# Moving the post-MLA normalisation of x (y = x · rstd) from the Vector engine to the Scalar engine at the boundary between the two blocks

A Trainium2 kernel in raw Bass, reviewed for correctness before it was run.

## The reference

~~~python
import jax, jax.numpy as jnp
from jax import lax
import numpy as np
D_MODEL = 2048
BATCH = 1
SEQ = 256
DEPTH = 2
CHUNK = 64
N_MIXERS = 2
N_A = (DEPTH + N_MIXERS - 1) // N_MIXERS
N_B = DEPTH // N_MIXERS
NORM_EPS = 1e-6
SGU_BLOCK = 128
SGU_WIDTH = 2 * D_MODEL
SGU_GROUPS = 16
SGU_GROUP_DIM = SGU_WIDTH // SGU_GROUPS
MLA_HEADS = 16
Q_LORA_RANK = 448
KV_LORA_RANK = 512
QK_NOPE_DIM = 128
QK_ROPE_DIM = 64
V_HEAD_DIM = 128
MLA_WIDTH = MLA_HEADS * V_HEAD_DIM
ROPE_THETA = 10000.0
Q_BLOCK = 128
def rms_norm(x, g):
    xf = x.astype(jnp.float32)
    y = xf * lax.rsqrt(jnp.mean(xf * xf, axis=-1, keepdims=True) + NORM_EPS)
    return (y * g.astype(jnp.float32)).astype(x.dtype)
def layer_norm(x, g):
    xf = x.astype(jnp.float32)
    mu = jnp.mean(xf, axis=-1, keepdims=True)
    var = jnp.mean(jnp.square(xf - mu), axis=-1, keepdims=True)
    return ((xf - mu) * lax.rsqrt(var + NORM_EPS) * g.astype(jnp.float32)).astype(x.dtype)
def apply_rope(x, cos, sin):
    xf = x.astype(jnp.float32)
    x1, x2 = jnp.split(xf, 2, axis=-1)
    return jnp.concatenate([x1 * cos - x2 * sin, x1 * sin + x2 * cos], axis=-1).astype(x.dtype)
def sgu_mixer(h, w_in, norm_g, w_s, b_s, w_out):
    B, S, _ = h.shape
    u, v, z = jnp.split(h @ w_in, 3, axis=-1)
    u = jax.nn.gelu(u, approximate=False)
    v = layer_norm(jax.nn.gelu(v, approximate=False), norm_g)
    t_chunk = jnp.arange(SGU_BLOCK) // CHUNK
    mask = (t_chunk[None, :] <= t_chunk[:, None]).astype(w_s.dtype)
    w = w_s * mask[None]
    vb = v.reshape(B, S // SGU_BLOCK, SGU_BLOCK, SGU_GROUPS, SGU_GROUP_DIM)
    vm = jnp.einsum('gts,bnsgc->bntgc', w, vb) + b_s.T[:, :, None]
    y = u * vm.reshape(B, S, SGU_WIDTH) * jax.nn.silu(z)
    return y @ w_out
def chunk_causal_attention(q_nope, q_rope, k_nope, k_rope, v):
    B, S, H, _ = q_nope.shape
    nqb = S // Q_BLOCK
    scale = (QK_NOPE_DIM + QK_ROPE_DIM) ** -0.5
    k_chunk = jnp.arange(S) // CHUNK
    def to_blocks(t):
        return jnp.moveaxis(t.reshape(B, nqb, Q_BLOCK, *t.shape[2:]), 1, 0)
    def one_block(args):
        idx, qn, qr = args
        s = (jnp.einsum('bqhd,bkhd->bhqk', qn, k_nope)
             + jnp.einsum('bqhd,bkd->bhqk', qr, k_rope)).astype(jnp.float32) * scale
        q_chunk = (idx * Q_BLOCK + jnp.arange(Q_BLOCK)) // CHUNK
        mask = k_chunk[None, :] <= q_chunk[:, None]
        p = jax.nn.softmax(jnp.where(mask, s, -1e30), axis=-1).astype(v.dtype)
        return jnp.einsum('bhqk,bkhd->bqhd', p, v)
    out = lax.map(one_block, (jnp.arange(nqb), to_blocks(q_nope), to_blocks(q_rope)))
    return jnp.moveaxis(out, 0, 1).reshape(B, S, H, V_HEAD_DIM)
def mla_mixer(h, w_in, q_norm_g, kv_norm_g, w_uq, w_ukv, w_out):
    B, S, _ = h.shape
    o1 = Q_LORA_RANK
    o2 = o1 + KV_LORA_RANK
    o3 = o2 + QK_ROPE_DIM
    cq, ckv, k_rope, z = jnp.split(h @ w_in, [o1, o2, o3], axis=-1)
    q = (rms_norm(cq, q_norm_g) @ w_uq).reshape(B, S, MLA_HEADS, QK_NOPE_DIM + QK_ROPE_DIM)
    kv = (rms_norm(ckv, kv_norm_g) @ w_ukv).reshape(B, S, MLA_HEADS, QK_NOPE_DIM + V_HEAD_DIM)
    q_nope, q_rope = q[..., :QK_NOPE_DIM], q[..., QK_NOPE_DIM:]
    k_nope, v = kv[..., :QK_NOPE_DIM], kv[..., QK_NOPE_DIM:]
    pos = jnp.arange(S, dtype=jnp.float32)
    inv_freq = ROPE_THETA ** (-jnp.arange(0, QK_ROPE_DIM, 2, dtype=jnp.float32) / QK_ROPE_DIM)
    ang = pos[:, None] * inv_freq[None, :]
    cos, sin = jnp.cos(ang), jnp.sin(ang)
    q_rope = apply_rope(q_rope, cos[:, None, :], sin[:, None, :])
    k_rope = apply_rope(k_rope, cos, sin)
    o = chunk_causal_attention(q_nope, q_rope, k_nope, k_rope, v)
    y = o.reshape(B, S, MLA_WIDTH) * jax.nn.silu(z)
    return y @ w_out
def first_inputs(seed: int = 0) -> dict:
    key = jax.random.key(seed)
    ks = jax.random.split(key, 17)
    f32 = jnp.float32
    D = D_MODEL
    def nrm(k, shape, s):
        return jax.random.normal(k, shape, f32) * s
    def gain(k, shape):
        return 1.0 + 0.05 * jax.random.normal(k, shape, f32)
    mla_in_cols = Q_LORA_RANK + KV_LORA_RANK + QK_ROPE_DIM + MLA_WIDTH
    return {
        'x': nrm(ks[0], (BATCH, SEQ, D), 1.0),
        'c': nrm(ks[1], (BATCH, D), 1.0),
        'ada_w': nrm(ks[2], (DEPTH, D, 3 * D), 0.5 * D ** -0.5),
        'ada_b': nrm(ks[3], (DEPTH, 3 * D), 0.01),
        'pre_g': gain(ks[4], (DEPTH, D)),
        'post_g': gain(ks[5], (DEPTH, D)),
        'sgu_w_in': nrm(ks[6], (N_A, D, 3 * SGU_WIDTH), D ** -0.5),
        'sgu_norm_g': gain(ks[7], (N_A, SGU_WIDTH)),
        'sgu_w_s': nrm(ks[8], (N_A, SGU_GROUPS, SGU_BLOCK, SGU_BLOCK), SGU_BLOCK ** -0.5),
        'sgu_b_s': gain(ks[9], (N_A, SGU_GROUPS, SGU_BLOCK)),
        'sgu_w_out': nrm(ks[10], (N_A, SGU_WIDTH, D), SGU_WIDTH ** -0.5),
        'mla_w_in': nrm(ks[11], (N_B, D, mla_in_cols), D ** -0.5),
        'mla_q_norm_g': gain(ks[12], (N_B, Q_LORA_RANK)),
        'mla_kv_norm_g': gain(ks[13], (N_B, KV_LORA_RANK)),
        'mla_w_uq': nrm(ks[14], (N_B, Q_LORA_RANK, MLA_HEADS * (QK_NOPE_DIM + QK_ROPE_DIM)), Q_LORA_RANK ** -0.5),
        'mla_w_ukv': nrm(ks[15], (N_B, KV_LORA_RANK, MLA_HEADS * (QK_NOPE_DIM + V_HEAD_DIM)), KV_LORA_RANK ** -0.5),
        'mla_w_out': nrm(ks[16], (N_B, MLA_WIDTH, D), MLA_WIDTH ** -0.5),
    }
def first_block(x, c, ada_w, ada_b, pre_g, post_g, sgu_w_in, sgu_norm_g, sgu_w_s, sgu_b_s, sgu_w_out,
              mla_w_in, mla_q_norm_g, mla_kv_norm_g, mla_w_uq, mla_w_ukv, mla_w_out):
    cond = jax.nn.silu(c)
    for i in range(DEPTH):
        mod = cond @ ada_w[i] + ada_b[i]
        shift, scale, gate = jnp.split(mod, 3, axis=-1)
        h = rms_norm(x, pre_g[i]) * (1 + scale[:, None, :]) + shift[:, None, :]
        j = i // N_MIXERS
        if i % N_MIXERS == 0:
            y = sgu_mixer(h, sgu_w_in[j], sgu_norm_g[j], sgu_w_s[j], sgu_b_s[j], sgu_w_out[j])
        else:
            y = mla_mixer(h, mla_w_in[j], mla_q_norm_g[j], mla_kv_norm_g[j], mla_w_uq[j], mla_w_ukv[j], mla_w_out[j])
        x = x + gate[:, None, :] * rms_norm(y, post_g[i])
    return x
DEPTH_2 = 1
HG_HEADS = 8
HG_KDIM = 128
HG_VDIM = 128
HG_QF = HG_HEADS * HG_KDIM
HG_WIDTH = HG_HEADS * HG_VDIM
HG_CHUNK = 64
AT_HEADS = 16
AT_KV_HEADS = 2
AT_HEAD_DIM = 64
AT_GROUP = AT_HEADS // AT_KV_HEADS
AT_WIDTH = AT_HEADS * AT_HEAD_DIM
AT_KV_WIDTH = AT_KV_HEADS * AT_HEAD_DIM
WINDOW = 128
BLOCK = 128
D_FF = 4 * D_MODEL
EPS = 1e-6
SPLIT_SIZES = (HG_QF, HG_QF, HG_WIDTH, HG_WIDTH, AT_WIDTH, AT_KV_WIDTH, AT_KV_WIDTH, D_MODEL, D_MODEL)
D_IN = sum(SPLIT_SIZES)
def rmsnorm(x, g):
    xf = x.astype(jnp.float32)
    y = xf * lax.rsqrt(jnp.mean(xf * xf, axis=-1, keepdims=True) + EPS)
    return (y * g.astype(jnp.float32)).astype(x.dtype)
def alibi_slopes(n):
    return jnp.asarray(2.0 ** (-8.0 * (np.arange(n, dtype=np.float32) + 1.0) / n), dtype=jnp.float32)
def hgrn2(q, f_logit, i, lb):
    bsz, t_len, _ = q.shape
    n_chunks = t_len // HG_CHUNK
    c = HG_CHUNK
    lb = lb.astype(jnp.float32)
    qf = jax.nn.silu(q.astype(jnp.float32))
    fg = lb + (1.0 - lb) * jax.nn.sigmoid(f_logit.astype(jnp.float32))
    kf = 1.0 - fg
    logf = jnp.log(fg)
    def chunks(a, d):
        return a.reshape(bsz, n_chunks, c, HG_HEADS, d).transpose(0, 1, 3, 2, 4)
    q_c = chunks(qf, HG_KDIM)
    k_c = chunks(kf, HG_KDIM)
    g_c = chunks(logf, HG_KDIM)
    v_c = chunks(i.astype(jnp.float32), HG_VDIM)
    cum = jnp.cumsum(g_c, axis=3)
    ref = cum[:, :, :, c // 2 - 1:c // 2]
    a = jnp.einsum('bnhck,bnhsk->bnhcs', q_c * jnp.exp(cum - ref), k_c * jnp.exp(ref - cum))
    causal = jnp.tril(jnp.ones((c, c), dtype=bool))
    a = jnp.where(causal, a, 0.0)
    o_intra = jnp.einsum('bnhcs,bnhsv->bnhcv', a, v_c)
    last = cum[:, :, :, -1:]
    q_out = q_c * jnp.exp(cum)
    k_state = k_c * jnp.exp(last - cum)
    decay_last = jnp.exp(last[:, :, :, 0, :])
    def step(state, xs):
        qo, ks, vs, dl = xs
        o = jnp.einsum('bhck,bhkv->bhcv', qo, state)
        state = dl[..., None] * state + jnp.einsum('bhck,bhcv->bhkv', ks, vs)
        return state, o
    xs = (jnp.moveaxis(q_out, 1, 0), jnp.moveaxis(k_state, 1, 0),
          jnp.moveaxis(v_c, 1, 0), jnp.moveaxis(decay_last, 1, 0))
    s0 = jnp.zeros((bsz, HG_HEADS, HG_KDIM, HG_VDIM), jnp.float32)
    _, o_inter = lax.scan(step, s0, xs)
    o = o_intra + jnp.moveaxis(o_inter, 0, 1)
    return o.transpose(0, 1, 3, 2, 4).reshape(bsz, t_len, HG_HEADS, HG_VDIM)
def swa_sinks(q, k, v, sinks):
    bsz, t_len = q.shape[0], q.shape[1]
    nb = t_len // BLOCK
    qb = q.reshape(bsz, nb, BLOCK, AT_KV_HEADS, AT_GROUP, AT_HEAD_DIM)
    pad = jnp.zeros((bsz, BLOCK, AT_KV_HEADS, AT_HEAD_DIM), k.dtype)
    def band(a):
        ap = jnp.concatenate([pad, a], axis=1).reshape(bsz, nb + 1, BLOCK, AT_KV_HEADS, AT_HEAD_DIM)
        return jnp.concatenate([ap[:, :-1], ap[:, 1:]], axis=2)
    kb = band(k)
    vb = band(v)
    scale = AT_HEAD_DIM ** -0.5
    s = jnp.einsum('bnqhgd,bnkhd->bnhgqk', qb, kb).astype(jnp.float32) * scale
    qi = jnp.arange(BLOCK)[:, None]
    kj = jnp.arange(2 * BLOCK)[None, :]
    dist = qi + BLOCK - kj
    in_band = (dist >= 0) & (dist < WINDOW)
    blk = jnp.arange(nb)[:, None, None]
    valid = in_band[None] & ((blk > 0) | (kj[None] >= BLOCK))
    slopes = alibi_slopes(AT_HEADS)
    bias = -slopes[:, None, None] * dist.astype(jnp.float32)[None]
    s = s + bias.reshape(AT_KV_HEADS, AT_GROUP, BLOCK, 2 * BLOCK)[None, None]
    s = jnp.where(valid[None, :, None, None], s, -jnp.inf)
    sink = sinks.astype(jnp.float32).reshape(AT_KV_HEADS, AT_GROUP)[None, None, :, :, None, None]
    m = jnp.maximum(jnp.max(s, axis=-1, keepdims=True), sink)
    p = jnp.exp(s - m)
    p = p / (jnp.sum(p, axis=-1, keepdims=True) + jnp.exp(sink - m))
    o = jnp.einsum('bnhgqk,bnkhd->bnqhgd', p.astype(v.dtype), vb)
    return o.reshape(bsz, t_len, AT_WIDTH)
def second_inputs(seed: int = 0) -> dict:
    key = jax.random.key(seed)
    ks = jax.random.split(key, 14)
    f32 = jnp.float32
    L = DEPTH_2
    return {
        "x": jax.random.normal(ks[0], (BATCH, SEQ, D_MODEL), f32),
        "norm_mix": 1.0 + 0.1 * jax.random.normal(ks[1], (L, D_MODEL), f32),
        "w_in": jax.random.normal(ks[2], (L, D_MODEL, D_IN), f32) * D_MODEL ** -0.5,
        "lb_logits": 0.5 * jax.random.normal(ks[3], (L, HG_QF), f32),
        "hg_norm": 1.0 + 0.1 * jax.random.normal(ks[4], (L, HG_VDIM), f32),
        "q_norm": 1.0 + 0.1 * jax.random.normal(ks[5], (L, AT_HEAD_DIM), f32),
        "k_norm": 1.0 + 0.1 * jax.random.normal(ks[6], (L, AT_HEAD_DIM), f32),
        "sinks": 0.5 * jax.random.normal(ks[7], (L, AT_HEADS), f32),
        "w_hg_out": jax.random.normal(ks[8], (L, HG_WIDTH, D_MODEL), f32) * HG_WIDTH ** -0.5,
        "w_at_out": jax.random.normal(ks[9], (L, AT_WIDTH, D_MODEL), f32) * AT_WIDTH ** -0.5,
        "w_out": jax.random.normal(ks[10], (L, D_MODEL, D_MODEL), f32) * D_MODEL ** -0.5,
        "norm_ffn": 1.0 + 0.1 * jax.random.normal(ks[11], (L, D_MODEL), f32),
        "w_up": jax.random.normal(ks[12], (L, D_MODEL, D_FF), f32) * D_MODEL ** -0.5,
        "w_down": jax.random.normal(ks[13], (L, D_FF, D_MODEL), f32) * (0.5 * D_FF ** -0.5),
    }
def second_block(x, norm_mix, w_in, lb_logits, hg_norm, q_norm, k_norm, sinks,
              w_hg_out, w_at_out, w_out, norm_ffn, w_up, w_down):
    bsz, t_len, _ = x.shape
    lbp = jax.nn.softmax(lb_logits.astype(jnp.float32), axis=0)
    lower_bounds = jnp.cumsum(lbp, axis=0) - lbp[0:1]
    offsets = [int(v) for v in np.cumsum(SPLIT_SIZES)[:-1]]
    for l in range(DEPTH_2):
        h = rmsnorm(x, norm_mix[l])
        z = h @ w_in[l]
        hq, hf, hi, hgate, aq, ak, av, g_hg, g_at = jnp.split(z, offsets, axis=-1)
        o_hg = hgrn2(hq, hf, hi, lower_bounds[l]).astype(x.dtype)
        o_hg = rmsnorm(o_hg, hg_norm[l]) * jax.nn.silu(hgate.reshape(bsz, t_len, HG_HEADS, HG_VDIM))
        y_hg = o_hg.reshape(bsz, t_len, HG_WIDTH) @ w_hg_out[l]
        qa = rmsnorm(aq.reshape(bsz, t_len, AT_HEADS, AT_HEAD_DIM), q_norm[l])
        ka = rmsnorm(ak.reshape(bsz, t_len, AT_KV_HEADS, AT_HEAD_DIM), k_norm[l])
        va = av.reshape(bsz, t_len, AT_KV_HEADS, AT_HEAD_DIM)
        y_at = swa_sinks(qa, ka, va, sinks[l]) @ w_at_out[l]
        mixed = jax.nn.sigmoid(g_hg) * y_hg + jax.nn.sigmoid(g_at) * y_at
        x = x + mixed @ w_out[l]
        h2 = rmsnorm(x, norm_ffn[l])
        x = x + jnp.square(jax.nn.relu(h2 @ w_up[l])) @ w_down[l]
    return x
def setup_inputs(seed=0):
    out = dict(first_inputs(seed))
    for name, value in second_inputs(seed + 1).items():
        if name != "x":
            out[name + "_2"] = value
    return out
def reference(
    x, c, ada_w, ada_b, pre_g, post_g, sgu_w_in, sgu_norm_g, sgu_w_s, sgu_b_s, sgu_w_out,
    mla_w_in, mla_q_norm_g, mla_kv_norm_g, mla_w_uq, mla_w_ukv, mla_w_out, norm_mix_2, w_in_2,
    lb_logits_2, hg_norm_2, q_norm_2, k_norm_2, sinks_2, w_hg_out_2, w_at_out_2, w_out_2,
    norm_ffn_2, w_up_2, w_down_2,
):
    x = first_block(
        x, c, ada_w, ada_b, pre_g, post_g, sgu_w_in, sgu_norm_g, sgu_w_s, sgu_b_s, sgu_w_out,
        mla_w_in, mla_q_norm_g, mla_kv_norm_g, mla_w_uq, mla_w_ukv, mla_w_out,
    )
    return second_block(
        x, norm_mix_2, w_in_2, lb_logits_2, hg_norm_2, q_norm_2, k_norm_2, sinks_2, w_hg_out_2,
        w_at_out_2, w_out_2, norm_ffn_2, w_up_2, w_down_2,
    )
_drawn_inputs = setup_inputs
def setup_inputs(seed=0):
    import zlib
    import numpy as np
    out = dict(_drawn_inputs(seed))
    spreads = {}
    factors = {'ada_b': 2.765,
     'sgu_norm_g': 5.411,
     'sgu_b_s': 4.506,
     'mla_q_norm_g': 7.779,
     'mla_kv_norm_g': 3.465,
     'q_norm_2': 3.831,
     'k_norm_2': 5.216,
     'sinks_2': 27.317}
    for name, (base, spread) in spreads.items():
        noise = np.random.default_rng([zlib.crc32(name.encode()), seed]).standard_normal(out[name].shape)
        drawn = base * np.exp(spread * noise) if base else spread * noise
        out[name] = __import__('jax').numpy.asarray(drawn.astype(out[name].dtype))
    for name, factor in factors.items():
        out[name] = (out[name] * factor).astype(out[name].dtype)
    return out
~~~

## The kernel before

This version passed the check below.

Parts that the change does not touch are left out, as marked.

~~~python
from collections import namedtuple
from contextlib import ExitStack, contextmanager
import concourse.bass as bass
import numpy as np
from concourse import mybir
ALU = mybir.AluOpType
ACT = mybir.ActivationFunctionType
F32 = mybir.dt.float32
F32R = mybir.dt.float32r
BF16 = mybir.dt.bfloat16
U32 = mybir.dt.uint32
AX = mybir.AxisListType.X
P = 128
T = 2
S = 256
D = 2048
KT = D // P
W2 = 4096
NB = 512
EPS = 1e-6
RAWS = 4
CHUNKS = 4
CW = 1024
AHEAD = 3
LAND = 96
MLA_SCALE = (128 + 64) ** -0.5
NEG = -1e30
QK_HEADS = ((16, 18), (0, 8), (8, 16))
C_ID, C_TRI, C_ROPE, C_MASK, C_DIST, C_SLOPE, C_SIN, C_EVEN, C_END = 0, 128, 256, 512, 896, 1280, 1296, 1552, 1554
A_C, A_PRE, A_POST, A_MIX, A_FFN, A_KVG, A_ROWS = 0, 16, 48, 80, 96, 112, 116
B_ADA, B_BS, B_QG, B_ROWS = 0, 96, 112, 116
# ... lines 32 to 73 left out
ADA_HEAD = 8
PHASES, PHASE_W, PHASE_A, LAST_A = 4, 12, 8, 4
GROUPS, LATE = 8, 4
GROUP_AFTER = {4: 1, 14: 2, 24: 3, 36: 4, 46: 5, 58: 6, 66: 7}
SUMMED_AFTER = (3, 4, 5, 6, 8, 9, 11, 12, 14, 15, 16, 17, 19, 20, 21, 22, 25, 26, 27, 28, 29, 30, 31, 32)
U_FIRST, U_LAST = 64, 80
FIRST = PHASES * PHASE_W
MIXED, HEADS_W = 128, 137
PARTIAL = 2 * 3 * PHASE_W
STAGED = PARTIAL + 2 * 59
BEFORE_FFN = STAGED - 8 * 8
LAST_BANKS = 0
SPATIAL = (0, 4, 1, 5, 2, 6, 3, 7)
HEADS = 16
HEADS_C = 2 * HEADS_W
# ... lines 89 to 102 left out
HEAD_CHUNKS = head_chunks()
# ... lines 104 to 106 left out
PIECES = ((0, 0), (0, 1), (1, 0), (1, 1), (0, 2), (1, 2), (0, 3), (1, 3))
PAIRS = tuple((t, p) for t in range(2) for p in range(4)) + tuple((t, p) for p in range(4, 8) for t in range(2))
TILE_PAIRS = tuple((t, p) for t in range(2) for p in range(8))
# ... lines 110 to 129 left out
OPENING = opening_chunks()
SPATIAL_AFTER = tuple(next(q for q, c in enumerate(OPENING) if c.turn == 2 * PHASE_W + j and c.ends) for j in range(0, 8, 2))
XT_BANKS = (3, 4, 2, 3, 4, 4, 4, 4)
# ... lines 133 to 143 left out
OPENING_SLABS = opening_slabs()
OPENING_RAW = {slab[1]: r for r, slab in enumerate(OPENING_SLABS) if slab[0] == "w"}
# ... lines 146 to 154 left out
FFN_UNITS = tuple(("out", 0, p) for p in range(2)) + tuple((kind, c - (kind == "down"), p) for c in range(4) for kind in ("up", "down")[:1 + (0 < c < 3)] for p in range(2)) + tuple(
    ("down", 2, p) for p in range(2)) + (("down", 3, 0),) + tuple(("last", 3, b) for b in range(2, 4))
PAIR_CHUNKS = (("a", 1), ("p", 0), ("a", 0), ("p", 1), ("a", 0), ("p", 2), ("a", 1), ("p", 3), ("b", 1), ("p", 4), ("b", 0), ("p", 5), ("a", 0),
               ("q", 0), ("q", 1), ("q", 2), ("q", 3), ("q", 4), ("q", 5))
PAIR_SLABS = ("a", "p0", "b", "p1", "p2", "q0", "q1", "q2")
BLOCK_CHUNKS = tuple(("d", k) for k in range(8))
BLOCK_SLABS = ("d0", "d1", "d2", "d3")
FFN_CHUNK = 550
PAIR = len(PAIR_CHUNKS)
MIX_BANKS = ((2, 3, 0, 1, 6), (0, 1, 2, 3, 6)) * 8 + ((6, 7, 0, 1, 2),)
TURN_AFTER = (6, 10, 14, 17)
# ... lines 166 to 190 left out
FFN_LOADS, FFN_PLACES = ffn_plan()
# ... lines 192 to 199 left out
LAST_READS = last_reads()
def build(nc, d, out):
    ctx = ExitStack()
    with ctx:
        def sb(name, shape, dt=F32):
            return ctx.enter_context(nc.sbuf_tensor(name, shape, dt))
        def sem(name):
            return ctx.enter_context(nc.semaphore(name))
# ... lines 208 to 214 left out
        gate_out = nc.dram_tensor("gate_out", (2, KT, P), F32, kind="Internal").ap()
# ... lines 216 to 229 left out
        a_hi = ctx.enter_context(nc.sbuf_tensor("a_hi", [P, KT, S], F32R, align_bytes=2 * CW))
        a_lo = ctx.enter_context(nc.sbuf_tensor("a_lo", [P, KT, S], F32R, align_bytes=2 * CW))
        hi = ctx.enter_context(nc.sbuf_tensor("hi", [P, CHUNKS, CW], F32R, align_bytes=2 * CW))
        lo = ctx.enter_context(nc.sbuf_tensor("lo", [P, CHUNKS, CW], F32R, align_bytes=2 * CW))
        x = sb("x", [P, T, D])
        v = sb("v", [P, T, W2])
        with nc.sbuf_tensor("y", [P, T, D], F32) as y:
            pass
        sum_hi = ctx.enter_context(nc.sbuf_tensor("sum_hi", [P, 2, 4, S], F32R))
        sum_lo = ctx.enter_context(nc.sbuf_tensor("sum_lo", [P, 2, 4, S], F32R))
# ... lines 240 to 243 left out
        with nc.sbuf_tensor("ws", [P, 16, P], F32) as ws, nc.sbuf_tensor("wt", [P, 16, P], F32) as wt, \
                nc.sbuf_tensor("gain", [P, W2], F32) as gain:
            xt = gain[:, :].rearrange("p (k s) -> p k s", k=KT)
        with ExitStack() as over:
            def ov(name, shape):
                return over.enter_context(nc.sbuf_tensor(name, shape, F32))
# ... lines 250 to 257 left out
            h_junk = over.enter_context(nc.sbuf_tensor("h_junk", [P, T, P], BF16))
# ... lines 259 to 265 left out
        b_hi = ctx.enter_context(nc.sbuf_tensor("b_hi", [P, KT, S], F32R, align_bytes=2 * CW))
        b_lo = ctx.enter_context(nc.sbuf_tensor("b_lo", [P, KT, S], F32R, align_bytes=2 * CW))
# ... lines 268 to 290 left out
        ps = ctx.enter_context(nc.psum_tensor("ps", [P, 8, NB], F32))
# ... lines 292 to 484 left out
        def hi_planned(act, q):
# ... lines 486 to 489 left out
            act.wait_ge(chunk_used, q + 1)
            nc.scalar.activation(by_rows(hi[:, q % CHUNKS, :]), raw_piece(place), ACT.Copy).then_inc(hi_ready, 1)
        def hi_next(act, n, ahead=AHEAD):
            q = n.chunk.base + ahead
# ... lines 494 to 502 left out
            nc.scalar.activation(hi[:, q % CHUNKS, 0:width], raw[:, r % RAWS, q % 2 * CW:q % 2 * CW + width],
                                 ACT.Copy).then_inc(hi_ready, 1)
        def act_steps(act, n, k, last=False):
            for s in range(k):
                if not last or s < k - AHEAD:
                    hi_next(act, n)
                n.chunk.base += 1
        def act_result(act, n, dst, func=ACT.Copy, aset=None, width=NB, normed=False):
            act.wait_ge(chunk_used, n.chunk.at(CHUNKS))
            if normed:
                act.wait_ge(n_rstd, n.nrm.base)
            for t in range(T):
                s = n.acc.base // 2 % 2 if aset is None else aset
                if dst is None:
                    act.wait_ge(stage_free, n.stg.at(t + 1))
                to = stage[:, t, :] if dst is None else dst(t)
                nc.scalar.activation(to, ps[:, 2 * s + t, 0:width], func, scale=rstd[:, t:t + 1] if normed else 1.0).then_inc(acc_free, 1)
            n.acc.base += 2
            if dst is None:
                n.stg.base += 2
        def mla_out(act, h):
            act.wait_ge(m_pv, 1 + h + 1)
            act.wait_ge(m_rcp, h + 1)
            for t in range(T):
                nc.scalar.activation(v[:, t, D + h * P:D + (h + 1) * P], ps[:, 5, t * P:(t + 1) * P], ACT.Copy,
                                     scale=m_rec[:, t:t + 1]).then_inc(m_out, 1)
        def act_pairs(act, n, n_turns, dst, func=ACT.Copy, raws=8, last=False):
            add = dict(raw=raws, chunk=16, acc=4, stg=0 if dst else 4)
            with turns(act, n, n_turns, **add) as i:
# ... lines 532 to 577 left out
        def act_squares(act, n, src, ready=None):
            for t in range(T):
                if ready is not None:
                    act.wait_ge(x_updated, ready + t + 1)
                one = src(t)
                if n.sq.base or t:
# ... lines 584 to 586 left out
        def act_root(act, n):
            act.wait_ge(n_var, n.nrm.base + 1)
            if n.nrm.base:
                act.wait_ge(n_rstd, n.nrm.base)
            nc.scalar.activation(sd[:, :], var[:, :], ACT.Sqrt).then_inc(n_sd, 1)
            n.nrm.base += 1
        def act_split(act, n, groups, dst, w=P, scale=None, modulated=False, fresh=False, bank=4):
            for g in range(groups):
                if modulated:
                    n.kept.base += 1
                    act.wait_ge(t_kept, n.kept.base)
                    source = tf[0:w, n.tg.base % 2, :]
                else:
                    act.wait_ge(t_turned, n.tg.base + 1)
                    source = ps[0:w, bank + n.tg.base % 2, :]
                if g == 0 and not fresh:
                    act.wait_ge(chunk_used, n.chunk.base + CHUNKS)
                if scale is None:
                    ins = nc.scalar.activation(dst[0:w, 2 * g:2 * g + 2, :], source.rearrange("p (k s) -> p k s", k=2), ACT.Copy)
                else:
                    for e in range(2):
                        ins = nc.scalar.activation(dst[0:w, 2 * g + e, :], source[:, e * S:(e + 1) * S], ACT.Copy, scale=scale(2 * g + e))
                ins.then_inc(t_hi, 1)
                n.tg.base += 1
        def act_tile_root(act, n, t):
            act.wait_ge(n_var, n.nrm.base + 1)
            act.wait_ge(n_rstd, n.nrm.base)
            nc.scalar.activation(sd[:, t:t + 1], var[:, t:t + 1], ACT.Sqrt).then_inc(n_sd, 1)
            n.nrm.base += 1
        def act_tile_square(act, n, t, s):
            act.wait_ge(block_sq, n.bsq.at(1))
            act.wait_ge(n_ss, n.sq.base)
            nc.scalar.activation(tile_junk[:, 0:NB], ps[:, 2 * s + t, :], ACT.Square, accum_out=bss[:, t, 3:4]).then_inc(block_sq, 1)
            n.bsq.base += 1
        def act_gated_square(act, t, b):
            nc.scalar.activation(gated_parts[:, 2 * b + t, :], y[:, t, b * NB:(b + 1) * NB], ACT.Square,
                                 accum_out=gx[:, t, 0, b:b + 1]).then_inc(gated_sq, 1)
        def act_block_gated(act, layer, b):
            act.wait_ge(y_gated, 6 * layer + 2 * b + 2)
            if layer:
                act.wait_ge(gated_sq, 8)
            for t in range(T):
                act_gated_square(act, t, b)
        def act_pair(act, n, i, t, p, layer, rounds_only=False):
            act.wait_ge(t_turned, n.tg.base + 1)
            to = slice(t * P, (t + 1) * P)
            for e in range(0 if rounds_only else 2):
                k, bank = 2 * p + e, ps[:, 4 + i % 4, e * P:(e + 1) * P]
                if layer is None:
                    ins = nc.scalar.activation(a_hi[:, k, to], bank, ACT.Copy, scale=va[:, A_MIX + k:A_MIX + k + 1])
                else:
                    if i >= 4 and e == 0:
                        act.wait_ge(t_lo, n.tg.base - 3)
                    ins = nc.scalar.activation(turned_x[:, i % 4, e, :], bank, ACT.Identity,
                                               bias=mod[:, layer, k:k + 1], scale=hscale[:, k:k + 1])
            if layer is not None:
                if not rounds_only:
                    ins.then_inc(t_kept, 1)
                n.kept.base += 1
                act.wait_ge(t_kept, n.kept.base)
                ins = nc.scalar.activation(a_hi[:, 2 * p:2 * p + 2, to], turned_x[:, i % 4, :, :], ACT.Copy)
            ins.then_inc(t_hi, 1)
            n.tg.base += 1
        def act_mixed_pair(act, n, up=None, between=None, late=None):
            place = FFN_PLACES[n.chunk.base]
            first = n.chunk.base
            def relu(t, second):
                one = v[:, t, up + second * NB:up + (second + 1) * NB]
                nc.scalar.activation(one, one, ACT.Relu, scale=rstd[:, t:t + 1]).then_inc(up_relu, 1)
            for s in range(PAIR):
                hi_next(act, n)
                n.chunk.base += 1
                if s == 1 and late:
                    late()
                if s == 2:
                    act.wait_ge(chunk_used, CHUNKS + first + 1)
                    act.wait_ge(acc_free, n.acc.at(4))
                    nc.scalar.activation(first_kept, ps[:, MIX_BANKS[place.pair][0], :], ACT.Copy).then_inc(p1_kept, 1)
                if up is not None and s in (13, 14):
                    act.wait_ge(acc_free, n.acc.at(s - 8))
                    act.wait_ge(n_rstd, n.nrm.base)
                    relu(s - 13, 0)
                if between and s in between:
# ... lines 670 to 678 left out
        def act_sums(act, k, x_set):
            act.wait_ge(x_mixed, k)
            nc.scalar.activation(sum_hi[:, x_set, :, :], sums, ACT.Copy).then_inc(x_mixed_hi, 1)
        @block.scalar
        def _(act):
# ... lines 684 to 690 left out
            act_root(act, n)
            act.wait_ge(n_rstd, n.nrm.base)
            for c0, c1 in ((0, NB), (NB, D)):
                for t in range(T):
                    ins = nc.scalar.activation(y[:, t, c0:c1], x[:, t, c0:c1], ACT.Copy, scale=rstd[:, t:t + 1])
                ins.then_inc(n_out, 1)
            def x_turned(g):
                act.wait_ge(t_turned, g + 1)
                nc.scalar.activation(xt[:, 2 * g:2 * g + 2, :], ps[:, XT_BANKS[g], :].rearrange("p (k s) -> p k s", k=2), ACT.Copy).then_inc(xt_kept, 1)
            def modulated(g):
                act.wait_ge(scales, g + 1)
                if g >= 2:
                    act.wait_ge(t_lo, g - 1)
                for k in range(2 * g, 2 * g + 2):
                    ins = nc.scalar.activation(tf[:, g % 2, k % 2 * S:(k % 2 + 1) * S], xt[:, k, :], ACT.Identity,
                                               bias=mod[:, 0, k:k + 1], scale=hscale[:, k:k + 1])
                ins.then_inc(t_kept, 1)
                act_split(act, n, 1, a_hi[:, 2 * g:2 * g + 2, :], modulated=True, fresh=True)
            def scaled(k):
# ... lines 710 to 712 left out
                for t in range(T):
                    piece = v[:, t, g * NB:(g + 1) * NB]
                    nc.scalar.activation(piece, piece, ACT.Identity, bias=nmr[:, t:t + 1], scale=rstd[:, t:t + 1]).then_inc(ln_scaled, 1)
            def gelu(j):
                for t in range(T):
# ... lines 718 to 778 left out
            act_pairs(act, n, 2, None, ACT.Silu, raws=12)
            act_blocks_turning(act, n, a_hi, ACT.Copy, lambda b, t: y[:, t, b * NB:(b + 1) * NB], evicted=3)
            for b, banks in enumerate((0, 2, 0)):
                act_steps(act, n, 6 if b else 8)
# ... lines 783 to 827 left out
            act_steps(act, n, 6)
            act_split(act, n, 2, b_hi[:, 4:8, :], scale=lambda k: va[:, A_KVG + k:A_KVG + k + 1], fresh=True)
            act_steps(act, n, 2)
            act_result(act, n, lambda t: v[:, t, D:D + 448], width=448)
# ... lines 832 to 836 left out
            def keys_kept():
                act.wait_ge(chunk_used, n.chunk.base + 1 + CHUNKS)
                for e in range(2):
                    nc.scalar.activation(m_kn[:, e * NB:(e + 1) * NB], ps[:, e, :], ACT.Copy).then_inc(m_kn_kept, 1)
            def values_kept(g):
                act.wait_ge(m_pv, 1 + 4 * g)
                for t in range(T):
                    nc.scalar.activation(m_v[:, t, :], ps[:, t, :], ACT.Copy).then_inc(m_v_kept, 1)
            def query_kept():
                nc.scalar.activation(m_qn, ps[:, 4, 0:S], ACT.Copy).then_inc(m_qn_kept, 1)
            def exped(h):
                act.wait_ge(m_maxed, h + 1)
# ... lines 849 to 857 left out
            act_steps(act, n, 1)
            act_split(act, n, 2, b_hi, 112, scale=lambda k: vb[0:112, B_QG + k:B_QG + k + 1], fresh=True)
            act_steps(act, n, 2)
            act.wait_ge(chunk_used, n.chunk.base + CHUNKS)
# ... lines 862 to 888 left out
                    gates_kept(h // 4)
                    act_steps(act, n, 2)
            act_steps(act, n, 1)
            n.chunk.base -= 1
            gates_kept(3)
            n.chunk.base += 1
            act_steps(act, n, 2)
            mla_out(act, HEADS - 1)
            act_steps(act, n, 1)
            place = turned_place(12)
            act_split(act, n, 1, b_hi[:, place:place + 2, :], fresh=True)
            act_steps(act, n, 1)
            act_split(act, n, 1, b_hi[:, place + 2:place + 4, :], fresh=True)
            act_steps(act, n, 3)
            act_block_squared(act, n, 0)
            for b in range(1, 3):
                act_steps(act, n, 4)
                if b == 1:
                    act.wait_ge(lb_diff, 1)
                    nc.scalar.activation(oml, oml, ACT.Exp).then_inc(lb_exp, 1)
                act_steps(act, n, 4)
                act_block_squared(act, n, b)
                act_block_gated(act, 1, b - 1)
            nc.scalar.activation(early[:, :], ones[:, :], ACT.Sqrt)
            act_steps(act, n, 5)
            act_block_gated(act, 1, 2)
            banks = n.acc.base // 2 % 2
            act.wait_ge(half_done, 2)
            act_tile_square(act, n, 0, banks)
            act_tile_root(act, n, 0)
            act.wait_ge(acc_free, n.acc.base + 5)
            act_gated_square(act, 0, 3)
            act_tile_root(act, n, 0)
            act_steps(act, n, 1)
            pairs = lambda *which: [act_pair(act, n, i, *TILE_PAIRS[i], None) for i in which]
            pairs(0)
            act.wait_ge(chunk_used, n.chunk.base + 2 + CHUNKS)
            act_tile_square(act, n, 1, banks)
            act_tile_root(act, n, 1)
            pairs(1)
            act.wait_ge(acc_free, n.acc.base + 6)
            act_gated_square(act, 1, 3)
            n.acc.base += 2
            act_steps(act, n, 1)
            pairs(2, 3)
            act_tile_root(act, n, 1)
            pairs(4, 5)
            act_steps(act, n, 2)
            pairs(6, 7, 8, 9, 10, 11)
            act_steps(act, n, 1)
            pairs(12, 13)
            act_steps(act, n, 1)
            pairs(14, 15)
            act_steps(act, n, 1)
            def head_roots(k):
                h0, h1 = QK_HEADS[k]
                act.wait_ge(q_ss, k + 1)
                nc.scalar.activation(nrm[:, 1, :, h0:h1], nrm[:, 0, :, h0:h1], ACT.Sqrt).then_inc(q_sd, 1)
            act_result(act, n, lambda t: y[:, t, 2 * NB:2 * NB + 256], width=256)
            for g in range(2):
                act_steps(act, n, 4)
                head_roots(g)
                act_steps(act, n, 2)
                act_steps(act, n, 2)
                act_result(act, n, lambda t: y[:, t, g * NB:(g + 1) * NB])
            def mixed_turn(half, i, first=False, last=False):
                act_steps(act, n, 2)
                act.wait_ge(w_maxed, n.swa.at(1))
                for e in range(2):
                    for t in range(T):
                        c0, c1 = (0, P) if t == 0 else (P, 3 * P)
                        nc.scalar.activation(swa_s[:, e, c0:c1], swa_s[:, e, c0:c1], ACT.Exp, bias=w_nm[:, e, t:t + 1],
                                             accum_out=w_sum[:, e, t:t + 1])
                for e in range(2):
                    ins = nc.scalar.activation(w_es[:, e, :], w_nm[:, e, :], ACT.Exp,
                                               bias=rows[:, bass.ds(i * 2 + (256 + 8 * half + e), 1)])
                ins.then_inc(w_exped, 1)
                act_steps(act, n, 6)
                act.wait_ge(w_pv, n.swa.at(1))
                nc.scalar.activation(y[:, half, bass.ds(i * S + 1024, S)], ps[:, 6, 0:S], ACT.Copy).then_inc(w_out, 1)
                n.swa.base += 1
                act.wait_ge(chunk_used, n.chunk.at(CHUNKS))
# ... lines 971 to 975 left out
                nc.scalar.activation(h_gate[:, :, :], part(3), ACT.Silu).then_inc(h_in, 1)
                nc.scalar.activation(h_v[:, :, :], part(2), ACT.Copy).then_inc(acc_free, 2)
                n.acc.base += 2
                act.wait_ge(h_fg, n.hg.at(1))
                nc.scalar.activation(h_g[:, :, :], h_f[:, :, :], ACT.Ln).then_inc(h_log, 1)
                act_steps(act, n, 2)
                act.wait_ge(h_turned, n.hg.at(1))
                nc.scalar.activation(h_cum[:, :], ps[:, 5, 0:S], ACT.Copy).then_inc(h_cumk, 1)
                act.wait_ge(h_diff, n.hg.at(1))
                nc.scalar.activation(h_e[:, 0, :], h_d[:, 0, :], ACT.Exp).then_inc(h_exp, 1)
                nc.scalar.activation(h_e[:, 1, :], h_d[:, 0, :], ACT.Exp, scale=-1.0).then_inc(h_exp, 1)
                nc.scalar.activation(h_e[:, 2, :], h_cum[:, :], ACT.Exp).then_inc(h_exp, 1)
                nc.scalar.activation(h_e[:, 3, :], h_d[:, 1, :], ACT.Exp, scale=-1.0).then_inc(h_exp, 1)
                act_steps(act, n, 3)
                act.wait_ge(h_amm, n.hg.at(1))
                nc.scalar.activation(h_kt[:, :, :], ps[:, 7, 0:S].rearrange("p (t c) -> p t c", t=T), ACT.Copy).then_inc(h_ktk, 1)
                act_steps(act, n, 2)
                act.wait_ge(h_om, n.hg.at(1))
# ... lines 994 to 1012 left out
            def attended(g):
                source = y[:, (g - 4) // 2, 1024 + g % 2 * NB:1024 + (g % 2 + 1) * NB]
                act.wait_ge(w_out, 1 + 8)
                nc.scalar.activation(b_hi[:, 2 * g:2 * g + 2, :], source.rearrange("p (k s) -> p k s", k=2), ACT.Copy).then_inc(t_hi, 1)
                n.tg.base += 1
            act.sem_inc(t_turned, 4)
            mixed = lambda g: act_split(act, n, 1, a_hi[:, 2 * g:2 * g + 2, :], fresh=True)
            gained = lambda g: act_split(act, n, 1, b_hi[:, 2 * g:2 * g + 2, :], fresh=True,
                                         scale=lambda k: va[:, A_FFN + 2 * g + k:A_FFN + 2 * g + k + 1])
            for b in range(4):
                for g in range(4):
# ... lines 1024 to 1163 left out
        def dve_root(dve, n, width):
            nc.vector.tensor_scalar(var[:, :], ss[:, :], 1.0 / width, EPS, ALU.mult, ALU.add).then_inc(n_var, 1)
            dve.wait_ge(n_sd, n.nrm.base + 1)
            nc.vector.reciprocal(rstd[:, :], sd[:, :]).then_inc(n_rstd, 1)
            n.nrm.base += 1
            dve.wait_ge(n_rstd, n.nrm.base)
        def dve_norm(dve, n, width):
            n.sq.base += 2
            dve.wait_ge(n_ss, n.sq.base)
            dve_root(dve, n, width)
        def blocks_norm(dve, n):
# ... lines 1175 to 1177 left out
            dve_root(dve, n, D)
        def dve_split(dve, n, groups, hi_to, lo_to, w=P, scale=None, bank0=4):
            for g in range(groups):
                dve.wait_ge(t_hi, n.tg.base + 1)
# ... lines 1182 to 1191 left out
                n.tg.base += 1
        def dve_split_modulated(dve, n, groups, hi_to, lo_to, scale, shift):
            def rest(g):
                dve.wait_ge(t_hi, g + 1)
# ... lines 1196 to 1223 left out
        def norm_x(dve, n):
            dve_norm(dve, n, D)
            for t in range(T):
                nc.vector.tensor_scalar(y[:, t, :], x[:, t, :], rstd[:, t:t + 1], None, ALU.mult).then_inc(n_out, 1)
        def dve_blocks_turning(dve, n, hi_to, lo_to, ada=None):
            for b in range(4):
# ... lines 1230 to 1242 left out
        def layer_out(dve, n, layer):
            blocks_norm(dve, n)
            for t in range(T):
                dve.wait_ge(y_gated, 8 * layer + 5 + t)
                nc.vector.scalar_tensor_tensor(out=x[:, t, :], in0=y[:, t, :], scalar=rstd[:, t:t + 1], in1=x[:, t, :],
                                               op0=ALU.mult, op1=ALU.add).then_inc(x_updated, 1)
        def dve_tile_ss(dve, n, t, squares):
            then(dve, n, nc.vector.tensor_reduce(ss[:, t:t + 1], squares[:, t:t + 1, :], AX, ALU.add))
            nc.vector.tensor_scalar(var[:, t:t + 1], ss[:, t:t + 1], 1.0 / D, EPS, ALU.mult, ALU.add).then_inc(n_var, 1)
        def dve_tile_rstd(dve, n, t, to=rstd):
            dve.wait_ge(n_sd, n.nrm.base + 1)
            nc.vector.reciprocal(to[:, t:t + 1], sd[:, t:t + 1]).then_inc(n_rstd, 1)
            n.nrm.base += 1
            dve.wait_ge(n_rstd, n.nrm.base)
        def dve_crossed(dve, t, b):
            at = slice(b * NB, (b + 1) * NB)
# ... lines 1259 to 1278 left out
        def dve_x_update(dve, t, b):
            at = slice(b * NB, (b + 1) * NB)
            nc.vector.scalar_tensor_tensor(out=x[:, t, at], in0=y[:, t, at], scalar=rgate[:, t:t + 1], in1=x[:, t, at],
                                           op0=ALU.mult, op1=ALU.add).then_inc(x_updated, 1)
        def dve_x_normal(dve, t, b, updated):
            dve.wait_ge(x_updated, updated)
            at = slice(b * NB, (b + 1) * NB)
            nc.vector.tensor_scalar(y[:, t, at], x[:, t, at], rstd[:, t:t + 1], None, ALU.mult).then_inc(n_out, 1)
        def dve_modulated(dve, n, i, t, p, layer, ahead):
            dve.wait_ge(t_turned, n.tg.base + ahead + 1)
# ... lines 1289 to 1358 left out
        def _(dve):
# ... lines 1360 to 1368 left out
            def first_rstd():
                dve.wait_ge(n_sd, n.nrm.base + 1)
                nc.vector.reciprocal(rstd[:, :], sd[:, :]).then_inc(n_rstd, 1)
                n.nrm.base += 1
            ada_sum(dve, n, 0, acc, early)
# ... lines 1374 to 1404 left out
            def end_of_block(j):
# ... lines 1406 to 1415 left out
                if j == 10:
                    dve.wait_ge(n_sd, n.nrm.base + 1)
                    nc.vector.reciprocal(rstd[:, :], sd[:, :]).then_inc(n_rstd, 1)
                    n.nrm.base += 1
                    dve.wait_ge(n_rstd, n.nrm.base)
                    nc.vector.scalar_tensor_tensor(out=nmr[:, :], in0=agg[:, :].rearrange("p (t k) -> p t k", k=2)[:, :, 0], scalar=-1.0,
                                                   in1=rstd[:, :], op0=ALU.mult, op1=ALU.mult).then_inc(centred, 1)
            ready = {c + 3 - (c == 4): g for c, g in GROUP_AFTER.items()}
            last_ends = {q: c.block for q, c in enumerate(OPENING) if c.ends and c.turn >= 3 * PHASE_W}
# ... lines 1425 to 1550 left out
            for i in range(4, 16):
                dve_pair(dve, n, i, *PAIRS[i], 1)
                if i in (4, 5, 6, 7):
                    dve_x_normal(dve, *PIECES[i], i + 1)
                if i in (9, 11, 13):
                    dve_steps(dve, n, 1)
# ... lines 1557 to 1561 left out
            for t in range(T):
                nc.vector.tensor_scalar(ckv[t], ckv[t], rstd[:, t:t + 1], None, ALU.mult).then_inc(c_ready, 1)
            dve_steps(dve, n, 6)
            dve_split(dve, n, 2, b_hi[:, 4:8, :], b_lo[:, 4:8, :], scale=lambda k: va[:, A_KVG + k:A_KVG + k + 1])
            dve_steps(dve, n, 2)
            n.acc.base += 2
            dve_steps(dve, n, 1)
            dve_norm(dve, n, 448)
            for t in range(T):
                nc.vector.tensor_scalar(cq[t], cq[t], rstd[:, t:t + 1], None, ALU.mult).then_inc(c_ready, 1)
            dve_steps(dve, n, 1)
            def rotate(bank, c0, to, signal):
# ... lines 1574 to 1605 left out
            ada_due()
            dve_split(dve, n, 2, b_hi, b_lo, 112, scale=lambda k: vb[0:112, B_QG + k:B_QG + k + 1])
            for k in range(4):
                dve_steps(dve, n, 1)
# ... lines 1610 to 1666 left out
            dve_steps(dve, n, 3)
            dve.wait_ge(rows_landed, 80)
            then(dve, n, nc.vector.tensor_scalar(rows[:, 128:192], rows[:, 128:192], 0.125, None, ALU.mult))
            nc.vector.tensor_tensor(oml, lb, lb, ALU.subtract).then_inc(lb_diff, 1)
            dve_steps(dve, n, 5)
            dve.wait_ge(lb_exp, 1)
            for k in range(4):
                piece = slice(k * S, (k + 1) * S)
                then(dve, n, nc.vector.reciprocal(lb[:, piece], oml[:, piece]))
                dve_steps(dve, n, 1)
            then(dve, n, nc.vector.tensor_tensor(oml, oml, lb, ALU.mult))
            dve_steps(dve, n, 1)
            then(dve, n, nc.vector.tensor_tensor(lb, oml, oml, ALU.subtract))
            dve_steps(dve, n, 1)
            nc.vector.tensor_scalar(oml, lb, -1.0, 1.0, ALU.mult, ALU.add).then_inc(lb_ready, 1)
            dve_steps(dve, n, 4)
            dve_block_crossed(dve, 1, 0)
            dve_block_crossed(dve, 1, 1)
            dve_steps(dve, n, 4)
            dve_block_crossed(dve, 1, 2)
            banks = (n.acc.base + 6) // 2 % 2
            n.acc.base += 6
            n.bsq.base += 7
            dve.wait_ge(block_sq, 2 + n.bsq.base)
            dve_tile_ss(dve, n, 0, bss)
            dve_tile_gated(dve, 1, 0, banks, 1)
            dve_tile_rstd(dve, n, 0, rgate)
            dve.wait_ge(acc_free, n.acc.base + 5)
            dve_crossed(dve, 0, 3)
            dve_tile_next(dve, n, 1, 0)
            dve_x_update(dve, 0, 0)
            dve_x_update(dve, 0, 1)
            dve_tile_rstd(dve, n, 0)
            dve_x_normal(dve, 0, 0, 9)
            dve_x_normal(dve, 0, 1, 10)
            dve_x_update(dve, 0, 2)
            dve_x_update(dve, 0, 3)
            dve_x_normal(dve, 0, 2, 11)
            pairs = lambda *which: [dve_pair(dve, n, i, *TILE_PAIRS[i], None) for i in which]
            pairs(0)
            dve_x_normal(dve, 0, 3, 12)
            n.bsq.base += 1
            dve.wait_ge(block_sq, 2 + n.bsq.base)
            dve_tile_ss(dve, n, 1, bss)
            dve_steps(dve, n, 1)
            pairs(1)
            dve_tile_gated(dve, 1, 1, banks, 1)
            dve_tile_rstd(dve, n, 1, rgate)
            dve.wait_ge(acc_free, n.acc.base + 6)
            dve_crossed(dve, 1, 3)
            pairs(2, 3)
            dve_tile_next(dve, n, 1, 1)
            dve_steps(dve, n, 1)
            dve_x_update(dve, 1, 0)
            dve_x_update(dve, 1, 1)
            dve_tile_rstd(dve, n, 1)
            n.acc.base += 2
            pairs(4, 5)
            dve_x_normal(dve, 1, 0, 13)
            dve_x_normal(dve, 1, 1, 14)
            dve_x_update(dve, 1, 2)
            dve_x_update(dve, 1, 3)
            dve_steps(dve, n, 1)
            dve_x_normal(dve, 1, 2, 15)
            dve_x_normal(dve, 1, 3, 16)
            dve_steps(dve, n, 1)
            pairs(6, 7, 8, 9, 10, 11, 12, 13)
            dve_steps(dve, n, 1)
            pairs(14, 15)
            dve_steps(dve, n, 2)
            def head_squares(k, evicted=None):
                h0, h1 = QK_HEADS[k]
                dve.wait_ge(acc_free, n.acc.base + 4 if evicted is None else evicted)
                sq = v[:, :, W2 - NB:W2 - NB + 64 * (h1 - h0)]
                then(dve, n, nc.vector.tensor_tensor(sq, y[:, :, 64 * h0:64 * h1], y[:, :, 64 * h0:64 * h1], ALU.mult))
                for t in range(T):
                    ins = nc.vector.tensor_reduce(nrm[:, 0, t, h0:h1], sq[:, t, :].rearrange("p (h c) -> p h c", c=64), AX, ALU.add)
                then(dve, n, ins)
                nc.vector.tensor_scalar(nrm[:, 0, :, h0:h1], nrm[:, 0, :, h0:h1], 1.0 / 64, EPS, ALU.mult, ALU.add).then_inc(q_ss, 1)
            def head_norms(k):
                h0, h1 = QK_HEADS[k]
                dve.wait_ge(q_sd, k + 1)
                then(dve, n, nc.vector.reciprocal(nrm[:, 2, :, h0:h1], nrm[:, 1, :, h0:h1]))
                for t in range(T):
                    yh = y[:, t, 64 * h0:64 * h1].rearrange("p (h c) -> p h c", c=64)
                    ins = nc.vector.tensor_tensor(yh, yh, nrm[:, 2, t, h0:h1].unsqueeze(2).broadcast_to([P, h1 - h0, 64]), ALU.mult)
                then(dve, n, ins)
                for t in range(T):
                    yh = y[:, t, 64 * h0:64 * h1].rearrange("p (h c) -> p h c", c=64)
                    if k:
                        ins = nc.vector.tensor_tensor(yh, yh, rows[:, 128:192].unsqueeze(1).broadcast_to([P, 8, 64]), ALU.mult)
                    else:
                        for e in range(2):
                            nc.vector.tensor_tensor(kdup[:, t, :, e * 64:(e + 1) * 64], yh,
                                                    rows[:, 192:256].unsqueeze(1).broadcast_to([P, 2, 64]), ALU.mult)
                        ins = nc.vector.tensor_copy(v_at[:, t, :], y[:, t, 1152:1280])
                ins.then_inc(q_normed, 1)
            def heads_kept(first, last):
# ... lines 1765 to 1877 left out
            gained = lambda g: dve_split(dve, n, 1, b_hi[:, 2 * g:2 * g + 2, :], b_lo[:, 2 * g:2 * g + 2, :],
                                         scale=lambda k: va[:, A_FFN + 2 * g + k:A_FFN + 2 * g + k + 1])
            for b in range(4):
                if b:
# ... lines 1882 to 2236 left out
        def pe_pair(pe, n, i, t, p, normal, free, freed):
            pe.wait_ge(n_out, normal)
            if i >= 4:
                pe.wait_ge(free, freed + i - 3)
# ... lines 2241 to 2253 left out
        def _(pe):
            n = Counts()
            mm = nc.tensor.matmul
            A, B = (a_hi, a_lo), (b_hi, b_lo)
# ... lines 2258 to 2270 left out
            def unread(bank, k):
                for _ in range(k):
                    mm(ps[:, bank, 0:P], ident, ident, start=True, stop=True)
            pe.wait_ge(n_out, 1)
            x_turned(0)
            x_turned(1)
            pe.wait_ge(n_out, 2)
            x_turned(2)
            pe_ada(pe, n)
# ... lines 2280 to 2633 left out
INPUTS = ["x", "c", "ada_w", "ada_b", "pre_g", "post_g", "sgu_w_in", "sgu_norm_g", "sgu_w_s", "sgu_b_s", "sgu_w_out",
# ... lines 2635 to 2637 left out
def kernel(**inputs):
# ... lines 2639 to 2645 left out
    for name, a in arrays.items():
        d[name[3:]] = nc.dram_tensor(name, a.shape, mybir.dt.from_np(a.dtype), kind="ExternalInput").ap()
    out = nc.dram_tensor("out", (1, S, D), F32, kind="ExternalOutput").ap()
# ... lines 2649 to 2652 left out
~~~

## The change

At the boundary between the MLA layer and the second block, the Vector engine carries the residual updates, the norm statistics and the low halves of the turned pairs. The change takes the eight `dve_x_normal` pieces off its queue and issues them on the Scalar engine through a new helper, `act_x_normal`. The helper waits for the tile's `rstd` and for the matching `x_updated` count, then writes `y` and increments `n_out` in the same piece order as before. The Tensor engine's waits in `pe_pair` therefore keep their numbers.

~~~diff
--- before.py
+++ after.py
@@ -626,8 +626,13 @@
             if layer:
                 act.wait_ge(gated_sq, 8)
             for t in range(T):
                 act_gated_square(act, t, b)
+        def act_x_normal(act, n, t, b, updated):
+            at = slice(b * NB, (b + 1) * NB)
+            act.wait_ge(n_rstd, n.nrm.base)
+            act.wait_ge(x_updated, updated)
+            nc.scalar.activation(y[:, t, at], x[:, t, at], ACT.Copy, scale=rstd[:, t:t + 1]).then_inc(n_out, 1)
         def act_pair(act, n, i, t, p, layer, rounds_only=False):
             act.wait_ge(t_turned, n.tg.base + 1)
             to = slice(t * P, (t + 1) * P)
             for e in range(0 if rounds_only else 2):
@@ -918,8 +923,10 @@
             act_tile_root(act, n, 0)
             act.wait_ge(acc_free, n.acc.base + 5)
             act_gated_square(act, 0, 3)
             act_tile_root(act, n, 0)
+            for b in range(4):
+                act_x_normal(act, n, 0, b, 9 + b)
             act_steps(act, n, 1)
             pairs = lambda *which: [act_pair(act, n, i, *TILE_PAIRS[i], None) for i in which]
             pairs(0)
             act.wait_ge(chunk_used, n.chunk.base + 2 + CHUNKS)
@@ -931,8 +938,10 @@
             n.acc.base += 2
             act_steps(act, n, 1)
             pairs(2, 3)
             act_tile_root(act, n, 1)
+            for b in range(4):
+                act_x_normal(act, n, 1, b, 13 + b)
             pairs(4, 5)
             act_steps(act, n, 2)
             pairs(6, 7, 8, 9, 10, 11)
             act_steps(act, n, 1)
@@ -1696,16 +1705,12 @@
             dve_tile_next(dve, n, 1, 0)
             dve_x_update(dve, 0, 0)
             dve_x_update(dve, 0, 1)
             dve_tile_rstd(dve, n, 0)
-            dve_x_normal(dve, 0, 0, 9)
-            dve_x_normal(dve, 0, 1, 10)
             dve_x_update(dve, 0, 2)
             dve_x_update(dve, 0, 3)
-            dve_x_normal(dve, 0, 2, 11)
             pairs = lambda *which: [dve_pair(dve, n, i, *TILE_PAIRS[i], None) for i in which]
             pairs(0)
-            dve_x_normal(dve, 0, 3, 12)
             n.bsq.base += 1
             dve.wait_ge(block_sq, 2 + n.bsq.base)
             dve_tile_ss(dve, n, 1, bss)
             dve_steps(dve, n, 1)
@@ -1721,15 +1726,11 @@
             dve_x_update(dve, 1, 1)
             dve_tile_rstd(dve, n, 1)
             n.acc.base += 2
             pairs(4, 5)
-            dve_x_normal(dve, 1, 0, 13)
-            dve_x_normal(dve, 1, 1, 14)
             dve_x_update(dve, 1, 2)
             dve_x_update(dve, 1, 3)
             dve_steps(dve, n, 1)
-            dve_x_normal(dve, 1, 2, 15)
-            dve_x_normal(dve, 1, 3, 16)
             dve_steps(dve, n, 1)
             pairs(6, 7, 8, 9, 10, 11, 12, 13)
             dve_steps(dve, n, 1)
             pairs(14, 15)
~~~

## The check

The check is the build for the chip, then a run in the instruction-level simulator with its race detector on. The run must end, and the outputs must be finite and agree with the reference within bounds. The ways it can end:

A. it passes
B. a data race: two accesses to the same memory (SBUF, PSUM or DRAM) that nothing orders, a PSUM bank conflict among them
C. a semaphore race: a wait that different increments can meet, or an increment or clear that is not ordered with a wait and can change what the wait sees
D. deadlock or hang: instructions wait on each other for ever, whether the build finds the cycle, the simulator stops, or the run times out
E. NaN or inf turns up in an output or on the way
F. wrong values: finite, but they differ from the reference by more than the check allows
G. a read of memory that was never written or still holds another tile's data, or an access out of bounds
H. the build refuses the kernel: no space, an operand or instruction that the hardware rules do not allow, or a check of the builder such as low-precision accumulation
I. the chip stops the program with an error

## The review, before the run

**Cross-engine order, tile 1 (highest risk).** `x_updated` stands at 8 after the first boundary. In this boundary the Vector engine's updates number as follows:
- (0,0) to (0,3) give 9 to 12.
- (1,0) to (1,3) give 13 to 16.

The removed calls confirm this, for example `dve_x_normal(dve, 1, 2, 15)`.

Scalar queue after the change: `pairs(2, 3)`, `act_tile_root(act, n, 1)`, then `act_x_normal(act, n, 1, b, 13 + b)` for b = 0..3, then `pairs(4, 5)`. All four waits, up to `x_updated >= 16`, stand in front of pair 4.

Vector queue after the change: `dve_x_update(dve, 1, 0)`, `dve_x_update(dve, 1, 1)`, `dve_tile_rstd(dve, n, 1)`, `pairs(4, 5)`, and only then `dve_x_update(dve, 1, 2)` and `dve_x_update(dve, 1, 3)`. Counts 15 and 16 come after pairs 4 and 5.

The body of `dve_pair` is left out. It has to form `a_lo` from the PSUM bank minus the rounded `a_hi`, which `act_pair` writes and signals with `ins.then_inc(t_hi, 1)`. The sibling `dve_split` shows the wait: `dve.wait_ge(t_hi, n.tg.base + 1)`. Nothing else raises `t_hi` for pair 4.

Trace:
1. The Scalar engine passes b = 0 and b = 1 on counts 13 and 14, then stops at `act.wait_ge(x_updated, 15)`.
2. The Vector engine finishes `dve_tile_rstd(dve, n, 1)` and stops in pair 4, waiting for a `t_hi` that the Scalar engine issues only after x_normal(1,3).
3. The Tensor engine can turn pairs 4 and 5, because `TILE_PAIRS[4]` and `[5]` are (0,4) and (0,5) and need only tile 0. That raises `t_turned` and releases neither engine.

Both queues are in order, so this cycle does not depend on timing. The old code had no such cycle: the normals sat in the Vector queue after `pairs(4, 5)`, and the Scalar engine had no `x_updated` wait there.

**Tile 0.** The Scalar engine waits for 9 to 12 before `pairs(0)`. The Vector engine issues all four tile-0 updates before its `pairs(0)`. The preceding `dve_tile_rstd(dve, n, 0)` needs `n_sd` from `act_tile_root(act, n, 0)`, which is ahead of the new loop. No cycle.

**`n_rstd`.** `act_tile_root` has raised `nrm.base`, so the wait asks for the reciprocal of exactly that root. For tile 1 that reciprocal precedes the Vector engine's `pairs(4, 5)`, so this wait is met.

**`n_out`.** There are eight increments before and eight after, in the same order: tile 0 b = 0..3, then tile 1. The Vector engine's earlier increments come before `x_updated` 9 in its queue, so the change of incrementing engine is ordered. No semaphore race.

**Buffers.**
- `y[:, t, at]` is last read by `dve_x_update` of the same piece, and the matching `x_updated` count orders the Scalar engine's write behind it.
- The `act_gated_square` calls that read block 3 increment `gated_sq`, which `dve_tile_next` waits for ahead of the tile's `dve_x_update` calls, so the same `x_updated` count covers them.
- `x` is read after its update has completed.
- `rstd` columns are per tile, so tile 1's reciprocal does not overwrite the column tile 0 reads.
- No new PSUM access is added.

**Operands and numerics.** `ACT.Copy` with `scale=rstd[:, t:t + 1]` into `y` is already used at the start of the kernel. The value is the same fp32 product. Shapes are [128, 512] on both sides.

**Least trusted place:** the Scalar loop over tile 1 placed before `pairs(4, 5)`, against the Vector engine's `dve_x_update(dve, 1, 2)` placed after its own `pairs(4, 5)`. Only a `dve_pair` that does not wait for `t_hi` would escape the cycle, and it could not then read `a_hi` safely.

A 2%, B 1%, C 1%, D 94%, E 0.5%, F 0.5%, G 0.5%, H 0.5%, I 0%

Forecast: D

## The result

The version deadlocked.

~~~text
DeadlockException: Deadlock detected!
simulate(): machine quiescent with 19 timeline(s) still parked — deadlock:
  core 0 I-10525: parked on SemWait { wait: SyncWait { sync_type: semaphore, id: 192, ant_name: Some("q_turned"), wait_mode: sem_ge_imm, wait_value: Some(1), wait_reg: None }, receive_overhead_ns: 35 }
  core 0 I-10528: parked on DeviceAcquire { device: Engine { engine: Pool, component: WAIT_STAGE }, role: OTHER, parts: DeviceParts { mask: 65535, mode: 0 } }
  core 0 I-17129: parked on SemWait { wait: SyncWait { sync_type: semaphore, id: 129, ant_name: Some("t_lo"), wait_mode: sem_ge_imm, wait_value: Some(58), wait_reg: None }, receive_overhead_ns: 12 }
  core 0 I-3401: parked on SemWait { wait: SyncWait { sync_type: semaphore, id: 144, ant_name: Some("x_updated"), wait_mode: sem_ge_imm, wait_value: Some(15), wait_reg: None }, receive_overhead_ns: 8 }
  core 0 I-3403: parked on DeviceAcquire { device: Engine { engine: Activation, component: WAIT_STAGE }, role: OTHER, parts: DeviceParts { mask: 65535, mode: 0 } }
  core 0 I-748: parked on SemWait { wait: SyncWait { sync_type: semaphore, id: 105, ant_name: Some("lo_ready"), wait_mode: sem_ge_imm, wait_value: Some(374), wait_reg: None }, receive_overhead_ns: 0 }
  core 0 I-7973: parked on SemWait { wait: SyncWait { sync_type: semaphore, id: 128, ant_name: Some("t_hi"), wait_mode: sem_ge_imm, wait_value: Some(57), wait_reg: None }, receive_overhead_ns: 7 }
  core 0 I-7974: parked on DeviceAcquire { device: Engine { engine: DVE, component: WAIT_STAGE }, role: OTHER, parts: DeviceParts { mask: 65535, mode: 0 } }
  core 0 I-7976: parked on DeviceAcquire { device: Engine { engine: DVE, component: WAIT_STAGE }, role: OTHER, parts: DeviceParts { mask: 65535, mode: 0 } }
  core 0 I-7977: parked on DeviceAcquire { device: Engine { engine: DVE, component: WAIT_STAGE }, role: OTHER, parts: DeviceParts { mask: 65535, mode: 0 } }
  core 0 I-7978: parked on DeviceAcquire { device: Engine { engine: DVE, component: WAIT_STAGE }, role: OTHER, parts: DeviceParts { mask: 65535, mode: 0 } }
  core 0 I-7979: parked on DeviceAcquire { device: Engine { engine: DVE, component: WAIT_STAGE }, role: OTHER, parts: DeviceParts { mask: 65535, mode: 0 } }
  core 0 I-7981: parked on DeviceAcquire { device: Engine { engine: DVE, component: WAIT_STAGE }, role: OTHER, parts: DeviceParts { mask: 65535, mode: 0 } }
  core 0 I-7983: parked on DeviceAcquire { device: Engine { engine: DVE, component: WAIT_STAGE }, role: OTHER, parts: DeviceParts { mask: 65535, mode: 0 } }
[cut]
~~~

## The repair

A later version passed the same check. Against the failing version:

~~~diff
--- before.py
+++ after.py
@@ -1720,23 +1720,22 @@
             dve.wait_ge(acc_free, n.acc.base + 6)
             dve_crossed(dve, 1, 3)
             pairs(2, 3)
             dve_tile_next(dve, n, 1, 1)
             dve_steps(dve, n, 1)
             dve_x_update(dve, 1, 0)
             dve_x_update(dve, 1, 1)
             dve_tile_rstd(dve, n, 1)
             n.acc.base += 2
-            pairs(4, 5)
             dve_x_update(dve, 1, 2)
             dve_x_update(dve, 1, 3)
-            dve_steps(dve, n, 1)
-            dve_steps(dve, n, 1)
+            pairs(4, 5)
+            dve_steps(dve, n, 2)
             pairs(6, 7, 8, 9, 10, 11, 12, 13)
             dve_steps(dve, n, 1)
             pairs(14, 15)
             dve_steps(dve, n, 2)
             def head_squares(k, evicted=None):
                 h0, h1 = QK_HEADS[k]
                 dve.wait_ge(acc_free, n.acc.base + 4 if evicted is None else evicted)
                 sq = v[:, :, W2 - NB:W2 - NB + 64 * (h1 - h0)]
                 then(dve, n, nc.vector.tensor_tensor(sq, y[:, :, 64 * h0:64 * h1], y[:, :, 64 * h0:64 * h1], ALU.mult))
~~~

## Why

**The fault.** Two in-order queues reach the same work in opposite order.

Scalar queue after the change, in code order:
1. `pairs(2, 3)`
2. `act_tile_root(act, n, 1)`
3. `act_x_normal(act, n, 1, b, 13 + b)` for b = 0..3, which waits for `x_updated` at 13, 14, 15 and 16
4. `pairs(4, 5)`, whose `act_pair` ends with `ins.then_inc(t_hi, 1)`

Vector queue, in code order:
1. `pairs(2, 3)`
2. `dve_x_update(dve, 1, 0)` and `dve_x_update(dve, 1, 1)`, which bring `x_updated` to 13 and 14
3. `dve_tile_rstd(dve, n, 1)`
4. `pairs(4, 5)`, which needs `t_hi`
5. `dve_x_update(dve, 1, 2)` and `dve_x_update(dve, 1, 3)`, which bring it to 15 and 16

Trip b = 2 of the Scalar loop waits for 15. Its holder, `dve_x_update(dve, 1, 2)`, stands behind the Vector engine's pair 4. Pair 4 waits for the `t_hi` increment of the Scalar engine's pair 4, and that stands behind trip b = 2. Neither can move.

**The message.** I-3401 is parked on `x_updated` with value 15, and I-3403 is held up at the Activation wait stage. So trips 13 and 14 passed, and so did the wait on `n_rstd` in front of them.

I-7973 is parked on `t_hi` with value 57, and I-7974 and its neighbours are held up at the DVE wait stage. Pairs 0 to 3 had their increments from the Scalar engine, so the first one missing is pair 4's. The body of `dve_pair` is left out, but this line shows the `t_hi` wait that it had to contain.

The waits on `t_lo` 58, `lo_ready` 374 and `q_turned` 1 fit engines waiting downstream of these two. Their code is left out, and the message alone does not prove it.

The earlier version had no such cycle. All of tile 1's normals were on the Vector queue after `pairs(4, 5)`, and the Scalar engine had no `x_updated` wait at this place.

**The repair.** The lines that matter move `dve_x_update(dve, 1, 2)` and `dve_x_update(dve, 1, 3)` in front of the Vector engine's `pairs(4, 5)`. Counts 15 and 16 then come before the Vector engine's first wait on pair 4. The four Scalar waits rest only on Vector work that does not depend on the Scalar engine's pair 4. The Scalar engine passes them, issues pair 4, raises `t_hi`, and the Vector engine goes on.

This cures the fault. The edge that closed the cycle is gone, and the data dependences remain.

Replacing two `dve_steps(dve, n, 1)` by one `dve_steps(dve, n, 2)` has nothing to do with it. The same number of steps is requested, and they still lie between pair 5 and pair 6.

Keeping the Vector order and moving trips b = 2 and 3 of the Scalar loop behind its `pairs(4, 5)` should also break the cycle (not run).

**What is not settled.** The runs do not show whether tile 0's loop would have been safe under another Vector order. The failing run did get past it. The absolute bases behind 57 and 58 cannot be counted from the code printed.

## On a chip

It would hang on a chip as well: the code makes each queue wait for an increment that sits behind the other queue's wait, so no timing can release it. This rests on the code, on the `t_hi` wait that the message shows in place of the left-out body of `dve_pair`, on the Trainium skill's "PSUM — Partial Sum Buffer", which calls the ScalarE and VectorE queues strict FIFO, and on its "Debugging Trainium Hangs", which lists an unsatisfiable set of semaphore waits as a cause of hangs; no chip run is shown.

## The review in hindsight

The review was right in letter and in cause. The deciding step was writing both queues out in code order and giving the updates numbers: "Counts 15 and 16 come after pairs 4 and 5." From that it named the exact stopping point, `act.wait_ge(x_updated, 15)`. The message shows that value, together with the `t_hi` wait on the other side.

It inferred the `t_hi` wait in the omitted `dve_pair` from `dve_split`, and said what would escape the cycle. The run confirmed the inference.

One small gap: "The Tensor engine can turn pairs 4 and 5" was argued from the tile 0 normals alone. `pe_pair` also has `pe.wait_ge(free, freed + i - 3)` for i >= 4, which the review did not discuss. The cycle stands either way, because the Scalar engine stops before it reaches pair 4's `t_turned` wait.

## What to carry to other kernels

When work moves from one in-order queue to another, its new wait blocks everything behind it on the receiving queue. List both queues in code order and check, for each new wait, that the increment it needs lies ahead of any instruction that waits, directly or through another engine, for the receiving queue's later work. Do this for every trip of a loop with its own count: here trips 13 and 14 passed and 15 could not. Keeping the semaphore totals and the order of increments unchanged does not show that the waits can be met.
